# A change to a kernel

A Trainium2 kernel in Tile. Each change is traced through the code before it is run; then its result is given, and at the end why.

## The inputs

From the reference program:

~~~python
D_MODEL = 1024
BATCH = 1
SEQ = 1024
DEPTH = 1
D_MIX = 1024
HG_HEADS = 4
HG_KDIM = 128
HG_VDIM = 128
HG_WIDTH = HG_HEADS * HG_VDIM
HG_CHUNK = 64
SW_HEADS = 4
SW_HDIM = 64
SW_WIDTH = SW_HEADS * SW_HDIM
SW_PATTERNS = ((128, 1), (512, 4), (2048, 16))
SW_BLOCK = 128
RK_HEADS = 4
RK_HDIM = 64
RK_WIDTH = RK_HEADS * RK_HDIM
RK_DECAY_LORA = 64
RK_AAA_LORA = 64
RK_MV_LORA = 32
RK_GATE_LORA = 128
RK_GN_EPS = 64e-5
HG_IN = 4 * HG_WIDTH
SW_IN = 3 * SW_WIDTH
RK_IN = 3 * RK_WIDTH + RK_DECAY_LORA + RK_AAA_LORA + RK_GATE_LORA
N_IN = HG_IN + SW_IN + RK_IN
D_FF = 2816
CONV_W = 3
PLE_DIM = 256
NORM_EPS = 1e-6
kernel_name = 'hymba_style_hgrn2_dilated_rwkv7_hybrid'
~~~

The reference program's inputs, by name, type and shape:

~~~text
x: float32 [1, 1024, 1024]
p: float32 [1, 1, 1024, 256]
w_in: float32 [1, 1024, 3840]
w_out: float32 [1, 1024, 1024]
norm_mix_g: float32 [1, 1024]
norm_ffn_g: float32 [1, 1024]
norm_ple_g: float32 [1, 1024]
final_norm_g: float32 [1024]
hgrn_lower_bounds: float32 [1, 512]
hgrn_gnorm_g: float32 [1, 512]
rwkv_mu: float32 [1, 1024]
rwkv_w0: float32 [1, 256]
rwkv_w2: float32 [1, 64, 256]
rwkv_a0: float32 [1, 256]
rwkv_a2: float32 [1, 64, 256]
rwkv_g2: float32 [1, 128, 256]
rwkv_k_k: float32 [1, 256]
rwkv_k_a: float32 [1, 256]
rwkv_r_k: float32 [1, 4, 64]
rwkv_ln_w: float32 [1, 256]
rwkv_ln_b: float32 [1, 256]
rwkv_v0: float32 [0, 256]
rwkv_v1: float32 [0, 256, 32]
rwkv_v2: float32 [0, 32, 256]
ffn_up: float32 [1, 1024, 5632]
ffn_conv_w: float32 [1, 3, 5632]
ffn_conv_b: float32 [1, 5632]
ffn_down: float32 [1, 2816, 1024]
ple_proj: float32 [1, 256, 1024]
ple_gate: float32 [1, 1024, 1024]
~~~

## The kernel

This version passes the check below. Parts that the changes do not touch are left out, as marked.

~~~python
import math
from contextlib import ExitStack
from itertools import chain
import numpy as np
import concourse.bass as bass
import concourse.tile as tile
from concourse import mybir
F32 = mybir.dt.float32
F32R = mybir.dt.float32r
U8 = mybir.dt.uint8
AF = mybir.ActivationFunctionType
ALU = mybir.AluOpType
AX = mybir.AxisListType
PSUM = bass.MemoryType.PSUM
P = 128
T = 1024
HT = 512
ND = 8
NFF = 22
EPS = 1e-6
GN_EPS = 64e-5
EXP_M05 = math.exp(-0.5)
PC_MIX, PC_FFN, PC_PLE, PC_FIN = 0, 8, 16, 24
PC_LB, PC_GN, PC_MU = 32, 36, 40
PC_W0, PC_A0, PC_KK, PC_KA, PC_RK, PC_LNW, PC_LNB = 48, 50, 52, 54, 56, 58, 60
PC_CW, PC_CB = 62, 62 + 132
PC_LORA = PC_CB + 44
PC_G2 = PC_LORA + 256
NPC = PC_G2 + 256
CC_ID, CC_BONE, CC_MSK, CC_Q, CC_HG, CC_RU = 0, 128, 256, 512, 640, 640 + 9 * 128
NC0 = 640
NCC = CC_RU + 128
# ... lines 33 to 37 left out
    same = (pp // 64) == (ff // 64)
# ... lines 39 to 55 left out
def interleave(order, streams):
    live = dict(streams)
    while live:
        for s in order:
            if s in live and next(live[s], STOP) is STOP:
                del live[s]
def handover(a, b, steps=14):
    for _ in range(steps):
        next(a)
        yield
    for i, _ in enumerate(b):
        if i == 1:
            for _ in a:
                yield
        yield
STOP = object()
class Trunk:
    def __init__(self, tc, a, out, dbg=None, stop=None):
        self.tc, self.nc, self.a, self.out = tc, tc.nc, a, out
        self.dbg = dbg or {}
        self.stop = stop
        self.uid = 0
    def nm(self, s):
        self.uid += 1
        return f"{s}_{self.uid}"
    def load_w(self, src):
        nc = self.nc
        raw = self.wpool.tile([P, 1024], F32, tag="wraw", name=self.nm("wraw"), bufs=2)
        nc.sync.dma_start(raw, src)
        return self.split_w(raw)
    WB = 6
    def split2(self, src, eng):
        nc = self.nc
        hi = self.wpool.tile([P, HT], F32R, tag="whi", name=self.nm("whi"), bufs=self.WB)
        self.cast = nc.scalar.copy(hi, src).ins
        lo = self.wpool.tile([P, HT], F32R, tag="wlo", name=self.nm("wlo"), bufs=self.WB)
        eng.tensor_tensor(lo, src, hi.bitcast(F32), ALU.subtract)
        return hi, lo
    def split_w(self, raw):
        parts = []
        for b in (0, 1):
            self.uid += 1
            parts.append(self.split2(raw[:, b * HT:(b + 1) * HT], self.nc.gpsimd if self.uid % 2 else self.nc.vector))
        def w(k):
            hi, lo = parts[k // 4]
            s = slice((k % 4) * P, (k % 4 + 1) * P)
            return hi[:, s], lo[:, s]
        return w
    def mm3(self, ps, w, x, first, last, halves=(0, 1)):
        nc = self.nc
        (wh, wl), (xh, xl) = w, x
        for hf in halves:
            nc.tensor.matmul(ps[hf], wh, xh[hf], start=first, stop=False)
        for hf in halves:
            nc.tensor.matmul(ps[hf], wh, xl[hf], start=False, stop=False)
        for hf in halves:
            nc.tensor.matmul(ps[hf], wl, xh[hf], start=False, stop=last)
    def dense(self, ps, w, X, ks, halves=(0, 1)):
        ks = list(range(ks)) if isinstance(ks, int) else ks
        for k in ks:
            self.mm3(ps, w(k), X[k], k == ks[0], k == ks[-1], halves)
    def xall(self):
        X = [({}, {}) for _ in range(ND)]
        for h in (1, 0):
            for k in range(ND):
                X[k][0][h] = self.xpool[h].tile([P, HT], F32R, tag=f"xh{k}", name=self.nm("xh"), bufs=1)
                X[k][1][h] = self.xpool[h].tile([P, HT], F32R, tag=f"xl{k}", name=self.nm("xl"), bufs=1)
        return X
    def split_x(self, dst, hf, src, alt=0):
        nc = self.nc
        hi, lo = dst
        nc.scalar.copy(hi[hf], src)
        eng = nc.gpsimd if alt else nc.vector
        eng.tensor_tensor(lo[hf], src, hi[hf].bitcast(F32), ALU.subtract)
    def rstd_bcast(self, acc, scale, eps, mxp):
        nc = self.nc
        ps, pb = mxp if isinstance(mxp, (tuple, list)) else (mxp.tile([P, n], F32, tag="mx", name=self.nm("ps_ss")) for n in (4, HT))
        return self.rstd_spread(self.rstd(ps, (acc,), scale, eps), pb)
    def rstd(self, ps, accs, scale=1.0 / 1024, eps=EPS):
        nc = self.nc
        for i, acc in enumerate(accs):
            n = acc.shape[1] // P
            pi = ps[:, n * i:n * i + n]
            for tb in range(n):
                nc.tensor.matmul(pi[:, tb:tb + 1], acc[:, tb * P:(tb + 1) * P], self.ones, start=True, stop=True)
            r = self.spool.tile([P, n], F32, tag="rst", name=self.nm("rst"), bufs=2)
            if i == 0:
                nc.vector.tensor_scalar(r, pi, scale, eps, ALU.mult, ALU.add)
            else:
                nc.vector.scalar_tensor_tensor(r, pi, scale, rl, ALU.mult, ALU.add)
            rl = r
        r2 = self.spool.tile([P, n], F32, tag="rst2", name=self.nm("rst2"), bufs=2)
        nc.gpsimd.tensor_tensor(r2, r, self.mhalf[:, :n], ALU.pow)
        return r2
    def rstd_spread(self, r2, pb):
        nc = self.nc
        for tb in range(r2.shape[1]):
            nc.tensor.matmul(pb[:, tb * P:(tb + 1) * P], r2[:, tb:tb + 1].broadcast_to([P, P]), self.ident,
                             start=True, stop=True, is_transpose=True)
        return pb
    def spread2(self, pb, r, n):
        for tb in range(n):
            for h in (0, 1):
                self.nc.tensor.matmul(pb[64 * h:64 * h + 64, tb * P:(tb + 1) * P],
                                      r[:, 2 * tb + h:2 * tb + h + 1].broadcast_to([P, 64]), self.ident,
                                      start=True, stop=True)
    def sq_acc(self, acc, src, first):
        nc = self.nc
        if first:
            nc.scalar.activation(acc, src, AF.Square)
        else:
            t = self.spool.tile([P, HT], F32, tag="sqt", name=self.nm("sqt"), bufs=2)
            nc.scalar.activation(t, src, AF.Square)
            nc.vector.tensor_tensor(acc, acc, t, ALU.add)
    def norm_apply(self, pb, h, g0, hf, X, pool=None):
        nc = self.nc
        for k in range(ND):
            t = (pool or self.spool).tile([P, HT], F32, tag="sqt", name=self.nm("nrm"), bufs=4 if pool else 2)
            nc.vector.scalar_tensor_tensor(t, h(k), self.par[:, g0 + k:g0 + k + 1], pb, ALU.mult, ALU.mult)
            self.split_x(X[k], hf, t, alt=k % 2)
    def build(self):
        tc, nc = self.tc, self.nc
        with ExitStack() as st:
            e = st.enter_context
            self.cpool = e(tc.tile_pool(name="const", bufs=1))
            self.spool = e(tc.tile_pool(name="small", bufs=2))
            self.wpool = e(tc.tile_pool(name="w", bufs=2))
            self.zpool = e(tc.tile_pool(name="z", bufs=1, space=bass.MemoryType.DRAM))
# ... lines 184 to 190 left out
            with tc.tile_pool(name="keep", bufs=1) as keep:
# ... lines 192 to 194 left out
            e(self.pool("edge", side="right")).tile([P, 40], F32, name="edge")
# ... lines 196 to 200 left out
            self.pxp = emb.enter_context(self.pool("px", side="right"))
            pb = self.phase_out(hp, mix[0], emb)
            self.ffn_norm(1, pb)
            psm.close()
            for n, ks in (("p6", range(4)), ("p5", range(4, ND))):
                self.TX[n] = [[self.xpool[1].tile([P, HT], F32R, tag=f"x{c}{k}", name=f"t{n}{c}{k}", bufs=1) for c in "hl"]
# ... lines 207 to 215 left out
    def pool(self, name, **kw):
        return self.tc.tile_pool(name=name, reuse_waits="tile", **{"bufs": 1, **kw})
    def slot(self, s):
        return self.slots.tile([P, T], F32, tag="slot", name=self.nm(s), bufs=self.NSLOT)
    def setup(self):
        nc = self.nc
        cp = self.cpool
        self.par = cp.tile([P, NPC], F32, name="par")
        self.cst = cp.tile([P, NC0], F32, name="cst")
# ... lines 225 to 228 left out
        self.cmask = cp.tile([P, NCC - NC0], U8, name="cmask")
        self.umask = self.cmask[:, CC_RU - NC0:CC_RU - NC0 + P]
        few = cp.tile([P, 8], F32, name="few")
# ... lines 232 to 236 left out
        self.mhalf = cp.tile([P, 16], F32, name="mhalf")
        nc.vector.memset(self.mhalf, -0.5)
        self.omm = cp.tile([P, 8], F32, name="omm")
    def load_params(self):
        nc = self.nc
        nc.sync.dma_start(self.cst, self.a["cst"][:, :NC0])
        nc.gpsimd.dma_start(self.par[:, PC_LORA:], self.a["par"][:, PC_LORA:])
        nc.gpsimd.tensor_scalar(self.omm, self.par[:, PC_MU:PC_MU + 8], -1.0, 1.0, ALU.mult, ALU.add)
    def load_masks(self, tp):
        t = tp.tile([P, NCC - NC0], F32, name="ctmp")
        self.nc.gpsimd.dma_start(t, self.a["cst"][:, NC0:])
        self.nc.gpsimd.tensor_copy(self.cmask, t)
    def hgmask(self, l):
        o = CC_HG - NC0 + l * P
        return self.cmask[:, o:o + P]
    def proj(self, j):
        ps = self.early.pop(j, None)
        if ps is None:
            w = self.load_w(self.a["w_in"][j])
            ps = self.dps.tile([P, T], F32, tag="dp", name=self.nm("dp"))
            self.dense({0: ps[:, :HT], 1: ps[:, HT:]}, w, self.X, ND)
        return ps
    def scale(self, ps, r):
        self.nc.vector.tensor_tensor(ps, ps, r, ALU.mult)
    def phase_mix(self):
        nc, tc = self.nc, self.tc
        self.mix_norm()
        with tc.tile_pool(name="slots", bufs=1) as slots:
# ... lines 265 to 269 left out
        with tc.tile_pool(name="hg", bufs=1) as slots, tc.tile_pool(name="sw", bufs=1) as sp:
# ... lines 271 to 273 left out
            self.swmask = sp.tile([P, T], F32, name="swmask")
            nc.scalar.dma_start(self.swmask, self.a["swm"])
            A = handover(self.hgrn_head(0), self.hgrn_head(2))
            B = handover(self.hgrn_head(1), self.hgrn_head(3))
# ... lines 278 to 281 left out
    TURNS = [i * 33 // 22 for i in range(23)]
    def mix_norm(self):
        nc = self.nc
        X = self.xall()
        self.X = X
        self.R = self.keep.tile([P, T], F32, name="rstd")
# ... lines 288 to 291 left out
        with self.tc.tile_pool(name="st", bufs=1) as sp:
            dummy = sp.tile([P, 1], F32, name="dummy")
            nc.scalar.activation(dummy, self.ones, AF.Square)
            nc.sync.dma_start(self.par[:, :PC_LORA], self.a["par"][:, :PC_LORA])
            xs = [[sp.tile([P, 2, HT], F32, name=f"x{k}_{hf}") for k in range(4)] for hf in (0, 1)]
            xT = self.a["xT"].rearrange("(a two) p t -> a p two t", two=2)
            raws = {}
            for hf, sl in enumerate(halves):
                raws[hf] = self.wpool.tile([P, 1024], F32, tag="wraw", name=self.nm("wraw"), bufs=2)
# ... lines 301 to 305 left out
            self.early = {j: self.dps.tile([P, T], F32, tag="dp", name=self.nm("dp")) for j in (0, 1)}
            self.early[2] = ps0.tile([P, T], F32, name="dp2")
            for hf, sl in enumerate(halves):
                acc = sp.tile([P, HT], F32, tag="sacc", name=self.nm("acc"), bufs=2)
                for k in range(ND):
                    x = xs[hf][k // 2][:, k % 2, :]
                    hi, lo = X[k][0][hf], X[k][1][hf]
                    nc.scalar.activation(hi, x, AF.Copy, scale=g[:, k:k + 1])
                    nc.vector.scalar_tensor_tensor(lo, x, g[:, k:k + 1], hi.bitcast(F32), ALU.mult, ALU.subtract)
                    for j in (0, 1):
                        self.mm3({hf: self.early[j][:, sl]}, w[j](k), X[k], k == 0, k == ND - 1, (hf,))
                    t = sp.tile([P, HT], F32, tag="ssq", name=self.nm("ssq"), bufs=4) if k else acc
# ... lines 318 to 320 left out
                pb = self.rstd_bcast(acc, 1.0 / 1024, EPS, [ps0.tile([P, n], F32, tag="n", name=self.nm("ps_ss"), bufs=2)
                                                            for n in (4, HT)])
                nc.scalar.copy(self.R[:, sl], pb)
                if hf == 0:
                    w[2] = self.load_w(self.a["w_in"][2])
                self.dense({hf: self.early[2][:, sl]}, w[2], X, ND, halves=(hf,))
    def project_rest(self, js):
        nc = self.nc
        for j in js:
            ps = self.proj(j)
            t = self.keep.tile([P, T], F32, tag="zst", name=self.nm("zst"), bufs=2)
# ... lines 332 to 337 left out
            d = self.zpool.tile([P, T], F32, tag=f"z{j}", name=f"z{j}")
            nc.sync.dma_start(d, t)
            self.z[j] = d
    def finish(self, kind, dst, src, r):
        if kind == 2:
            self.nc.vector.tensor_tensor(dst, src, r, ALU.mult)
        else:
            self.scale(src, r)
            self.nc.scalar.activation(dst, src, AF.Sigmoid)
        if kind in (1, 3):
            self.nc.vector.tensor_tensor(dst, dst, src, ALU.mult)
    def project_late(self, js):
        nc = self.nc
        for j in js:
            w = self.load_w(self.a["w_in"][j])
            t = self.keep.tile([P, T], F32, tag="zst", name=self.nm("zst"), bufs=2)
            d = self.zpool.tile([P, T], F32, tag=f"z{j}", name=f"z{j}")
            kind = (j - 8) % 4 if j < 24 else 2
            turn = j < 24 and kind < 3
            for hf in (0, 1):
                ps = self.mxp.tile([P, HT], F32, tag="mx", name=self.nm("zp"))
# ... lines 359 to 369 left out
    def zload(self, j, pool_slot, eng=None):
        t = pool_slot("zl")
        (eng or self.nc.sync).dma_start(t, self.z[j])
        return t
    def mix_in(self, j, ti, name, slot=None):
        nc = self.nc
        ps = self.proj(j)
        self.scale(ps, self.R)
        t = (slot or self.slot)(name)
        nc.scalar.activation(t, ps, AF.Copy, scale=self.omm[:, ti:ti + 1])
        nc.vector.scalar_tensor_tensor(t[:, 1:], ps[:, :T - 1], self.par[:, PC_MU + ti:PC_MU + ti + 1],
                                       t[:, 1:], ALU.mult, ALU.add)
        return t
    def rwkv(self):
# ... lines 384 to 390 left out
        for p in (0, 1):
            d = {}
            with tc.tile_pool(name=f"pre{p}", bufs=1) as tp:
# ... lines 394 to 396 left out
            with tc.tile_pool(name=f"rk{p}", bufs=1) as rp:
# ... lines 398 to 405 left out
    FILL = (6, 4, 4, 4)
    def rwkv_prep(self, p, tp, lt, d):
        nc, par = self.nc, self.par
        def tr(name):
            return tp.tile([P, T], F32, tag="tr", name=self.nm(name), bufs=8)
        def col(c):
            return par[:, c + p:c + p + 1]
# ... lines 413 to 419 left out
        nc.scalar.activation(sq, k, AF.Square, scale=col(PC_KK))
        pss = mxp.tile([P, 16], F32, tag="mx", name=self.nm("kks"))
        for tb in range(8):
            nc.tensor.matmul(pss[:, 2 * tb:2 * tb + 2], sq[:, tb * P:(tb + 1) * P], self.bone2, start=True, stop=True)
        r1 = self.spool.tile([P, 16], F32, tag="kr1", name=self.nm("kr1"), bufs=1)
        nc.vector.tensor_scalar(r1, pss, 1e-24, None, ALU.max)
        r2 = self.spool.tile([P, 16], F32, tag="kr2", name=self.nm("kr2"), bufs=1)
        nc.gpsimd.tensor_tensor(r2, r1, self.mhalf, ALU.pow)
        w, a = tr("w"), tr("a")
        for hf in (0, 1):
            sl = slice(hf * HT, (hf + 1) * HT)
            ps = mxp.tile([P, HT], F32, tag="mx", name=self.nm("lo"))
            nc.tensor.matmul(ps, par[0:64, PC_LORA + p * P:PC_LORA + (p + 1) * P], lt[0:64, sl], start=True, stop=True)
            nc.scalar.activation(w[:, sl], ps, AF.Sigmoid, bias=col(PC_W0))
            ps = mxp.tile([P, HT], F32, tag="mx", name=self.nm("lo"))
            nc.tensor.matmul(ps, par[64:128, PC_LORA + p * P:PC_LORA + (p + 1) * P], lt[64:128, sl], start=True, stop=True)
            nc.scalar.activation(a[:, sl], ps, AF.Sigmoid, bias=col(PC_A0))
        nc.scalar.activation(w, w, AF.Exp, scale=-EXP_M05)
# ... lines 438 to 452 left out
        for hf in (0, 1):
            sl = slice(hf * HT, (hf + 1) * HT)
            pb = mxp.tile([P, HT], F32, tag="mx", name=self.nm("kkb"))
            self.spread2(pb, r2[:, 8 * hf:8 * hf + 8], 4)
            nc.vector.scalar_tensor_tensor(kkn[:, sl], k[:, sl], col(PC_KK), pb, ALU.mult, ALU.mult)
        ar = self.slots.tile([P, 16, 2, 64], F32, tag="rk_ar", name=self.nm("ar"), bufs=1)
        def c3(t):
            return t.rearrange("p (c i) -> p c i", i=64)
        g3, kk3 = c3(gam), c3(kkn)
        be, kh = self.slot("bhat"), self.slot("khat")
# ... lines 463 to 473 left out
        gC = self.spool.tile([P, 16], F32, tag="gC", name=self.nm("gC"), bufs=1)
# ... lines 475 to 478 left out
        for hf in (0, 1):
            sl = slice(hf * HT, (hf + 1) * HT)
            pb = mxp.tile([P, HT], F32, tag="mx", name=self.nm("bon"))
# ... lines 482 to 484 left out
    def block_diag(self, pool, name, src, eng):
        if (pool, name) not in self.bd:
            t = pool.tile([P, 4, 2, 64], F32, tag=name, name=self.nm(name), bufs=1)
            self.nc.gpsimd.memset(t, 0.0)
            self.bd[(pool, name)] = t
        t = self.bd[(pool, name)]
        for h in (0, 1):
            q = slice(64 * h, 64 * h + 64)
            (eng.copy if eng is self.nc.scalar else eng.tensor_copy)(t[q, :, h, :], src[q])
        return t
    QUADS = tuple((slice(64 * h, 64 * h + 64), 64 * h) for h in (0, 1))
    def by_head(self, out, *terms):
        for i, (w, o, x) in enumerate(terms):
            for q, c in self.QUADS:
                self.nc.tensor.matmul(out[q], w[q, o + c:o + c + 64], x[q], start=i == 0, stop=i == len(terms) - 1)
    def rwkv_scores(self, p, tp, d):
# ... lines 501 to 504 left out
        for g in range(4):
            cs = slice(4 * g, 4 * g + 4)
            ps = mxp.tile([P, 4, 64], F32, tag="mx", name=self.nm("sc"))
# ... lines 508 to 512 left out
    def rwkv_inverse(self, p, tp, d):
        nc = self.nc
        zs = self.zpool.tile([P, T], F32, tag=f"scz{p}", name=f"scz{p}")
        nc.sync.dma_start(zs, d["sc"].rearrange("p c i -> p (c i)"))
        At = tp.tile([64, 32, 32], F32, tag="tr", name=self.nm("At"), bufs=8)
# ... lines 518 to 522 left out
        Tb = tp.tile([64, 32, 32], F32, tag="tr", name=self.nm("Tb"), bufs=8)
        nc.gpsimd.memset(Tb, 0.0)
        nc.gpsimd.memset(Tb.rearrange("p a b -> p (a b)")[:, 0:1024:33], 1.0)
        tmp = tp.tile([64, 1024], F32, tag="tr", name=self.nm("Tt"), bufs=8)
# ... lines 527 to 532 left out
        Ub = tp.tile([64, 32, 32], F32, tag="tr", name=self.nm("Ub"), bufs=8)
        nc.vector.tensor_copy(Ub, Tb.rearrange("p i c -> p c i"))
        for nm, t, q in (("T", Tb, nc.sync), ("U", Ub, nc.scalar)):
            z = self.zpool.tile([64, T], F32, tag=f"{nm}z{p}", name=f"{nm}z{p}")
            q.dma_start(z, t.rearrange("p i c -> p (i c)"))
            c = self.slots.tile([P, 16, 32], F32, tag=f"rk_{nm}", name=self.nm("Tc"), bufs=1)
# ... lines 539 to 542 left out
    def rwkv_main(self, p, rp, sg, d):
        y = self.slot("y")
        y3 = y.rearrange("p (c v) -> p c v", v=64)
        S = None
        d.update(y=y, y3=y3)
        for g in range(4):
            S = self.rwkv_group(p, g, rp, d, y3, S)
            if g == 2:
                self.rwkv_norm(p, sg, d, 0)()
    def rwkv_norm(self, p, sg, d, hf):
        nc, mxp, par = self.nc, self.mxp, self.par
        y, y3 = d["y"], d["y3"]
        def col(c):
            return par[:, c + p:c + p + 1]
        sl, cs = slice(hf * HT, (hf + 1) * HT), slice(8 * hf, 8 * hf + 8)
        y, y3 = y[:, sl], y3[:, cs, :]
        if hf == 0:
            d["o"] = self.keep.tile([P, T], F32, tag="oc", name=self.nm("oc"), bufs=2)
        o = d["o"][:, sl]
        mean = self.spool.tile([P, 8], F32, tag="kr1", name=self.nm("gnm"), bufs=1)
# ... lines 563 to 566 left out
        var = self.spool.tile([P, 8], F32, tag="kr2", name=self.nm("gnv"), bufs=1)
        nc.vector.tensor_reduce(var, o.rearrange("p (c v) -> p c v", v=64), AX.X, ALU.add)
        nc.vector.tensor_scalar(var, var, 1.0 / 64, GN_EPS, ALU.mult, ALU.add)
        rs = self.spool.tile([P, 8], F32, tag="kr3", name=self.nm("gnr"), bufs=1)
        nc.gpsimd.tensor_tensor(rs, var, self.mhalf[:, :8], ALU.pow)
        nc.vector.tensor_tensor(y3, y3, rs.unsqueeze(2).broadcast_to([P, 8, 64]), ALU.mult)
        def finish():
            pt = mxp.tile([P, HT], F32, tag="mx", name=self.nm("yt"))
            for c in range(4):
                nc.tensor.transpose(pt[:, c * P:(c + 1) * P], y[:, c * P:(c + 1) * P], self.ident)
            nc.vector.tensor_scalar(o, pt, col(PC_LNW), col(PC_LNB), ALU.mult, ALU.add)
            nc.vector.tensor_tensor(o, o, d["bv"][:, sl], ALU.add)
            pg = mxp.tile([P, HT], F32, tag="mx", name=self.nm("pg"))
            nc.tensor.matmul(pg, par[:, PC_G2 + p * P:PC_G2 + (p + 1) * P], sg[:, sl], start=True, stop=True)
            nc.vector.tensor_tensor(o, o, pg, ALU.mult)
            if hf:
                self.o[6 + p] = d["o"]
                self.dump(f"o{6 + p}", d["o"])
        return finish
    def dump(self, name, t):
        if name in self.dbg:
            self.nc.sync.dma_start(self.dbg[name], t)
    def rwkv_group(self, p, g, rp, d, y3, S):
# ... lines 590 to 592 left out
        def c3(t):
            return t.rearrange("p (c i) -> p c i", i=64)[:, cs, :]
        def rt(name, shape, bufs=1):
            return rp.tile(shape, F32, tag=name, name=self.nm(name), bufs=bufs)
# ... lines 597 to 605 left out
        add = self.bd[(rp, "add")]
# ... lines 607 to 611 left out
        RB = rt("rb", [P, 4, 256])
        Kt = rt("kt", [P, 4, P])
        Vt = rt("vt", [P, 4, 64])
        for src, dst in ((abf, Xr[:, :, 0:128]), (bbf, RB[:, :, 128:256]), (kbf, Kt)):
            pt = mxp.tile([P, 4, P], F32, tag="mx", name=self.nm("pt"))
# ... lines 617 to 619 left out
        pt = mxp.tile([P, 2, P], F32, tag="mx", name=self.nm("pt"))
# ... lines 621 to 627 left out
        AB = rt("ABt", [P, 4, P])
        AK = rt("AKt", [P, 4, P])
        RK = rt("RKt", [P, 4, P])
        def spread(dst, src, m, eng):
            eng.tensor_tensor(dst.rearrange("p u (h i) -> p u h i", i=64),
                              src.unsqueeze(2).broadcast_to([P, 4, 2, 64]),
                              msk[:, m, :, :].unsqueeze(1).broadcast_to([P, 4, 2, 64]), ALU.mult)
# ... lines 635 to 641 left out
        Y = rt("Y", [P, 4, P])
        py = mxp.tile([P, 4, P], F32, tag="mx", name=self.nm("py"))
# ... lines 644 to 646 left out
        ps = mxp.tile([P, 4, 64], F32, tag="mx", name=self.nm("sc"))
        for u in range(4):
            for q, _ in self.QUADS:
                nc.tensor.matmul(ps[q, u, :], c3(d["be"])[q, u, :], ar[q, 4 * g + u, 1, :], start=True, stop=True)
        spread(RB[:, :, 0:128], ps, 1, nc.vector)
        ps = mxp.tile([P, 4, 2, 64], F32, tag="mx", name=self.nm("sc"))
# ... lines 653 to 657 left out
        pu = mxp.tile([P, 4, P], F32, tag="mx", name=self.nm("pu"))
# ... lines 659 to 661 left out
        pk = mxp.tile([P, 4, 64], F32, tag="mx", name=self.nm("pk"))
# ... lines 663 to 665 left out
        X = rt("X", [P, 4, 192])
        for hh in (0, 1):
            px = mxp.tile([P, 2, 192], F32, tag="mx", name=self.nm("px"))
# ... lines 669 to 671 left out
        GM = rt("GM", [P, 4, 256])
        addf = add.rearrange("p u a h i -> p u (a h i)")
        for hh in (0, 1):
            pg = mxp.tile([P, 2, 256], F32, tag="mx", name=self.nm("pgm"))
# ... lines 676 to 678 left out
        N = rt("N", [P, 4, 64])
        pn = mxp.tile([P, 4, 64], F32, tag="mx", name=self.nm("pn"))
# ... lines 681 to 683 left out
        py = mxp.tile([P, 4, 64], F32, tag="mx", name=self.nm("pyo"))
        for u in range(4):
# ... lines 686 to 690 left out
            elif c < 15:
                Sn = rt("S", [P, 64], bufs=3)
                pS = mxp.tile([P, 64], F32, tag="mx", name=self.nm("pS"))
# ... lines 694 to 697 left out
            S = Sn
# ... lines 699 to 704 left out
    def hgrn_setup(self):
# ... lines 706 to 708 left out
        e = sp.tile([P, 4], F32, tag="lbe", name="lbe", bufs=1)
        nc.vector.tensor_tensor(e, lb, lb, ALU.subtract)
        nc.scalar.activation(e, e, AF.Exp)
        s = sp.tile([P, 4], F32, tag="lbs", name="lbs", bufs=1)
        nc.vector.reciprocal(s, e)
        nc.vector.tensor_tensor(s, s, e, ALU.mult)
        self.lb = self.cpool.tile([P, 4], F32, name="lb")
        nc.vector.tensor_tensor(self.lb, s, s, ALU.subtract)
        self.olb = self.cpool.tile([P, 4], F32, name="olb")
        nc.vector.tensor_scalar(self.olb, self.lb, -1.0, 1.0, ALU.mult, ALU.add)
    def hgrn_head(self, h):
        nc, mxp, par, spool = self.nc, self.mxp, self.par, self.spool
        j0 = 8 + 4 * h
        def view(t, off, *dims):
            return bass.AP(t.tensor, t.offset + off, [t.ap[0], *dims])
# ... lines 724 to 733 left out
        S = self.slot("hS")
        nc.gpsimd.memset(S[:, HT:], 0.0)
        S3 = [S[:, a:a + HT].rearrange("p (c i) -> p c i", i=P) for a in (0, HT)]
        def mask(l):
            return self.hgmask(l).unsqueeze(1).broadcast_to([P, 4, P])
# ... lines 739 to 741 left out
        for i in (0, 1):
            sc = mxp.tile([P, 4, P], F32, tag="mx", name=self.nm("hsc"))
# ... lines 744 to 747 left out
        def blocks(l):
            n = 1 << (l - 1)
            return n, HT // n, ([HT + n, 2], [2 * n, 256 // n], [1, n])
        def keys(l):
            n, nb, half = blocks(l)
            ks = spool.tile([P, HT], F32, tag="sqt", name=self.nm("ks"), bufs=2)
            nc.scalar.copy(view(ks, 0, [n, 2], [2 * n, nb // 2], [1, n]), view(k, 0, *half))
            return ks
        ks = keys(1)
        yield
        for l in range(1, 8):
            n, nb, half = blocks(l)
            qq = view(qt, 0, *half)
            sc = mxp.tile([P, 4, P], F32, tag="mx", name=self.nm("hsc"))
# ... lines 762 to 780 left out
        V = self.slot("hV")
        for hf in (0, 1):
            pt = mxp.tile([P, HT], F32, tag="mx", name=self.nm("vt"))
# ... lines 784 to 787 left out
        for hf in (0, 1):
            pt = mxp.tile([P, HT], F32, tag="mx", name=self.nm("vt"))
# ... lines 790 to 793 left out
        st = self.slot("hst")
        def at(cc, swap=False):
            c = (4 + cc if cc < 4 else 7 - cc) ^ (4 if swap else 0)
            return slice(c * P, (c + 1) * P)
        for hf in (0, 1):
            pk = mxp.tile([P, 4, P], F32, tag="mx", name=self.nm("hkv"))
# ... lines 800 to 817 left out
        for hf in (0, 1):
            po = mxp.tile([P, 4, P], F32, tag="mx", name=self.nm("hpo"))
# ... lines 820 to 830 left out
        ss = spool.tile([P, 8], F32, tag="hss", name=self.nm("hss"))
        nc.vector.tensor_reduce(ss, sq.rearrange("p (c v) -> p c v", v=P), AX.X, ALU.add)
        nc.vector.tensor_scalar(ss, ss, 1.0 / P, EPS, ALU.mult, ALU.add)
        rs = spool.tile([P, 8], F32, tag="hrs", name=self.nm("hrs"))
# ... lines 835 to 838 left out
        for hf in (0, 1):
            sl = slice((1 - hf) * HT, (2 - hf) * HT)
            pt = mxp.tile([P, HT], F32, tag="mx", name=self.nm("vt"))
# ... lines 842 to 869 left out
    def swa_load(self, sp, p):
        d = {"p": p}
        for i, n in enumerate("qkv"):
            d[n] = self.zload(24 + 3 * p + i, lambda n: sp.tile([P, T], F32, tag="sslot", name=self.nm(n), bufs=4),
                              self.nc.gpsimd)
        return d
    def swa_values_in(self, d):
        nc, vc = self.nc, d["v"]
        V = self.sp.tile([P, T], F32, tag="sslot", name=self.nm("sV"), bufs=4)
        for hf in (0, 1):
            pt = self.mxp.tile([P, HT], F32, tag="mx", name=self.nm("vt"))
            for c in range(4):
                nc.tensor.transpose(pt[:, c * P:(c + 1) * P], vc[:, hf * HT + c * P:hf * HT + (c + 1) * P], self.ident)
            nc.scalar.copy(V[:, hf * HT:(hf + 1) * HT], pt)
        d["V"] = V.rearrange("p (b c) -> p b c", c=P)
    HEADS = slice(0, 64), slice(64, 128)
    def swa_scores(self, sp, d, qb):
        nc = self.nc
        qi, nk = qb % 4, (qb + 1) * P
        if qi == 0:
            d["den"] = sp.tile([P, 16], F32, tag="sden", name=self.nm("sden"), bufs=2)
        den = d["den"]
        pq = [self.dps.tile([P, T], F32, tag="dp", name=self.nm("swq")) for _ in self.HEADS]
# ... lines 893 to 897 left out
        for h in (0, 1):
            lg = sp.tile([P, T], F32, tag="lg", name=self.nm("lg"), bufs=4)
# ... lines 900 to 907 left out
    def swa_turn(self, sp, qb, den, lgs):
        nc, nk, pT = self.nc, (qb + 1) * P, []
        for lg in lgs:
            t = sp.tile([P, T], F32, tag="pT", name=self.nm("pT"), bufs=2)
            pT.append(t)
            for b in range(0, nk, HT):
                w = min(HT, nk - b)
                pt = self.mxp.tile([P, HT], F32, tag="mx", name=self.nm("swt"))
                for kb in range(w // P):
                    nc.tensor.transpose(pt[:, kb * P:(kb + 1) * P], lg[:, b + kb * P:b + (kb + 1) * P], self.ident)
                (nc.vector.tensor_copy if b else nc.scalar.copy)(t[:, b:b + w], pt[:, :w])
        return qb, den, pT
    def swa_values(self, sp, d, qb, den, pT):
        nc = self.nc
        if qb == 0:
            d["o"] = self.keep.tile([P, T], F32, tag="zst", name=self.nm("ob"), bufs=2)
        o = d["o"]
        po = self.mxp.tile([P, P], F32, tag="mx", name=self.nm("swo"))
# ... lines 926 to 932 left out
    def swa_out(self, d, qb, o, den):
        nc, k = self.nc, 4 + d["p"]
        pd = self.mxp.tile([P, HT], F32, tag="mx", name=self.nm("swd"))
        self.spread2(pd, den, 4)
        os = slice((qb - 3) * P, (qb + 1) * P)
        nc.vector.tensor_tensor(o[:, os], o[:, os], pd, ALU.mult)
        if qb == 7:
            self.o[k] = o
            self.dump(f"o{k}", o)
            self.o_split(k)
    def o_split(self, k):
        if self.O is None:
            self.done.append(k)
            return
        for hf in (0, 1):
            self.split_x(self.O[k], hf, self.o[k][:, hf * HT:(hf + 1) * HT], alt=hf)
    def phase_out(self, hp, x0, emb):
        nc = self.nc
        self.h = [hp.tile([P, T], F32, name=f"h{k}") for k in range(ND)]
        self.hd = [[self.zpool.tile([P, HT], F32, tag=f"hd{k}_{hf}", name=f"hd{k}_{hf}") for hf in (0, 1)] for k in range(ND)]
        for k in range(ND):
            nc.scalar.dma_start(self.h[k], self.a["xT"][k])
        acc = hp.tile([P, HT], F32, name="acc")
        turns = [(0, (0, 1)), (1, (0, 1)), *((m, (0,)) for m in range(2, ND)), *((m, (1,)) for m in range(2, ND))]
        ws = [self.load_w(self.a["w_out"][m]) for m, _ in turns[:2]]
        def rows(m, halves):
            ps = self.dps.tile([P, T], F32, tag="dp", name=self.nm("dp"))
# ... lines 960 to 974 left out
        pb = self.rstd_bcast(acc, 1.0 / 1024, EPS, self.mxp)
# ... lines 976 to 979 left out
        self.ped = [self.zpool.tile([P, T], F32, tag=f"pe{m}", name=f"pe{m}") for m in range(ND)]
# ... lines 981 to 992 left out
        pb = self.rstd_bcast(acc, 1.0 / 1024, EPS, self.mxp)
        self.ffn_first()
        for m in range(5):
            self.embed(m, pw, px, self.dps.tile([P, T], F32, tag="dp", name=self.nm("dp")))
        self.pe_in = (pw, px)
        return pb
    def embed(self, m, pw, px, ps):
        s = slice(m * P, (m + 1) * P)
        for k in (0, 1):
            (wh, wl), (xh, xl) = pw[k], px[k]
            self.mm3({0: ps[:, :HT], 1: ps[:, HT:]}, (wh[:, s], wl[:, s]),
                     ({0: xh[:, :HT], 1: xh[:, HT:]}, {0: xl[:, :HT], 1: xl[:, HT:]}), k == 0, k == 1)
        t = self.wpool.tile([P, T], F32, tag="wraw", name=self.nm("pst"), bufs=2)
        self.nc.scalar.copy(t, ps)
        self.nc.scalar.dma_start(self.ped[m], t)
    def tile16(self, i, dt):
        return self.t16.tile([P, HT], dt, tag=f"t{i}", name=self.nm(f"t{i}"), bufs=1)
    def pe_load(self, raws, dst, pool, src, k):
        raw = raws.tile([P, T], F32, tag="praw", name=self.nm("praw"), bufs=2)
        self.nc.sync.dma_start(raw, self.a[src][k])
        hi, lo = (pool.tile([P, T], F32R, name=self.nm(n)) for n in ("peh", "pel"))
        for c in (slice(0, HT), slice(HT, T)):
            self.nc.scalar.copy(hi[:, c], raw[:, c])
            self.nc.vector.tensor_tensor(lo[:, c], raw[:, c], hi[:, c].bitcast(F32), ALU.subtract)
        dst.append((hi, lo))
    def mul(self, *jobs):
        nc = self.nc
        for k in range(4):
            s = slice(k * P, (k + 1) * P)
            for part in range(3):
                for ps, w, X, start in jobs:
                    nc.tensor.matmul(ps, w[part == 2][:, s], X[k][part == 1], start=start and k == part == 0,
                                     stop=k == 3 and part == 2, skip_group_check=not start)
    def banks(self, tag):
        return self.fps.tile([P, T], F32, tag=tag, name=self.nm("b" + tag), bufs=2)
    def load_up(self, j):
        t = self.ep.tile([P, T], F32, tag="raw", name=self.nm("raw"), bufs=4)
        self.nc.sync.dma_start(t, self.a["ffn_up"][j])
        return t
    def op_tiles(self, pool, *names):
        for n in names:
            self.TX[n] = [[pool.tile([P, HT], F32R, name=f"t{n}{p}{k}") for p in "hl"] for k in range(4)]
    def op_split(self, n, k, src):
        hi, lo = self.TX[n][k]
        self.nc.scalar.copy(hi, src)
        self.nc.vector.tensor_tensor(lo, src, hi.bitcast(F32), ALU.subtract)
    def ffn_norm(self, hf, pb):
        def steps():
            for k in (0, 1, 2, 3, 4, 5, 6, 7) if hf == 0 else (0, 4, 1, 5, 2, 6, 3, 7):
                t = self.h[k][:, hf * HT:(hf + 1) * HT]
                self.nc.vector.scalar_tensor_tensor(t, t, self.par[:, PC_FFN + k:PC_FFN + k + 1], pb, ALU.mult, ALU.mult)
                if hf == 0:
                    self.op_split("p2" if k >= 4 else "p1", k % 4, t)
                yield
        return steps() if hf == 0 else list(steps())
    def ffn_first(self):
        self.units = [{"f": f} for f in range(NFF)]
        for d in self.units[:2]:
            d["raw"], d["rav"] = self.load_up(d["f"]), self.load_up(NFF + d["f"])
        for d in self.units[:2]:
            d["w1"] = self.split2(d["raw"][:, :HT], self.nc.vector)
    def ffn_operands(self, hs, up, emb):
        nc, h = self.nc, self.h
        V, G = nc.vector, nc.gpsimd
# ... lines 1057 to 1062 left out
        def t4(k):
            V.scalar_tensor_tensor(B21[k], us[k], -1.0, B21[k], ALU.mult, ALU.subtract)
        for k in range(4):
            V.tensor_tensor(B11[k], B11[k], B12[k], ALU.subtract)
            us[k] = self.spool.tile([P, HT], F32, tag="sqt", name=self.nm("nu"), bufs=2)
# ... lines 1068 to 1094 left out
    def keep_first(self, d):
        d["e"] = self.ep.tile([P, HT], F32, tag="e", name=self.nm("e"), bufs=2)
        self.nc.scalar.copy(d["e"], d["G"][:, :HT])
    def phase_up(self):
        nc, par, ep, cv, TX = self.nc, self.par, self.ep, self.cv, self.TX
        V, G = nc.vector, nc.gpsimd
        NK = NFF // 2
        self.gz = {n: [self.zpool.tile([P, HT], F32, tag=f"g{n}{k}", name=f"g{n}{k}") for k in range(NK)]
                   for n in ("b11", "b21", "b22", "t7", "u", "t4", "t5")}
        ncw = self.cpool.tile([P, 3 * NFF], F32, name="ncw")
# ... lines 1105 to 1107 left out
        def sums(d):
            a11, a12 = d["raw"][:, :HT], d["raw"][:, HT:]
            a21, a22 = d["rav"][:, :HT], d["rav"][:, HT:]
            s7 = ep.tile([P, HT], F32, tag="s7", name=self.nm("s7"), bufs=1)
            V.tensor_tensor(s7, a11, a21, ALU.add)
            s6 = ep.tile([P, HT], F32, tag="s6", name=self.nm("s6"), bufs=2)
            V.tensor_tensor(s6, s7, a22, ALU.add)
            V.tensor_tensor(a21, a21, a22, ALU.add)
            d["s"] = {"3": s6, "4": a22, "5": a21, "6": s6, "7": s7, "2": a12}
        def w(d, n):
            if n == "3":
                V.tensor_tensor(d["s"]["3"], d["s"]["3"], d["s"]["2"], ALU.add)
            return self.split2(d["s"][n], V if n in "7" else G)
        def unit(d, prev):
# ... lines 1122 to 1139 left out
            if new:
                d["G"] = self.banks("g")
                jobs.append((d["G"][:, :HT], ws["1"], TX["p1"], True))
            if jobs:
                self.mul(*jobs)
# ... lines 1145 to 1149 left out
            if "V" not in d:
                d["V"] = self.banks("v")
            jobs = [(d["V"][:, :HT], ws["6"], TX["p6"], True)]
            if prev:
                jobs.append((prev["V"][:, :HT], ws["4"], TX["p4"], False))
            self.mul(*jobs)
            d["v"] = cv.tile([P, HT], F32, tag="v", name=self.nm("v"), bufs=2)
            V.tensor_tensor(d["v"], d["e"], d["V"][:, :HT], ALU.add)
            if prev:
                V.tensor_tensor(prev["V"][:, :HT], prev["V"][:, :HT], prev["e"], ALU.add)
                conv(prev, 1)
                gate(prev)
            jobs = [(d["G"][:, HT:], ws["5"], TX["p5"], True)]
            if new:
                jobs.append((d["G"][:, :HT], ws["2"], TX["p2"], False))
            self.mul(*jobs)
            x = cv.tile([P, HT], F32, tag="x", name=self.nm("x"), bufs=1)
            V.tensor_tensor(x, d["e"], d["G"][:, HT:], ALU.add)
            self.mul((d["V"][:, :HT], ws["7"], TX["p7"], False))
            V.tensor_tensor(d["V"][:, HT:], x, d["V"][:, :HT], ALU.add)
        def conv(d, part):
# ... lines 1171 to 1173 left out
            t = cv.tile([P, T], F32, tag="cg" if part == 0 else "ct", name=self.nm("ct"), bufs=2 - part)
            cw = [ncw[:, i * NFF + f:i * NFF + f + 1] if part else par[:, PC_CW + i * 44 + j:PC_CW + i * 44 + j + 1]
                  for i in range(3)]
            nc.scalar.activation(t, u, AF.Identity, bias=par[:, PC_CB + j:PC_CB + j + 1], scale=cw[2])
            V.scalar_tensor_tensor(t[:, 1:], u[:, :T - 1], cw[1], t[:, 1:], ALU.mult, ALU.add)
            V.scalar_tensor_tensor(t[:, 2:], u[:, :T - 2], cw[0], t[:, 2:], ALU.mult, ALU.add)
# ... lines 1180 to 1182 left out
        def gate(d):
# ... lines 1184 to 1194 left out
            t5, u, t4 = (cv.tile([P, HT], F32, tag=n, name=self.nm(n)) for n in ("t5", "u", "t4"))
# ... lines 1196 to 1206 left out
        ws = {n: w(prev, n) for n in "34"}
        self.mul((prev["G"][:, HT:], ws["3"], TX["p3"], False))
        V.tensor_tensor(prev["G"][:, HT:], prev["G"][:, HT:], prev["v"], ALU.add)
        conv(prev, 0)
        self.mul((prev["V"][:, :HT], ws["4"], TX["p4"], False))
        V.tensor_tensor(prev["V"][:, :HT], prev["V"][:, :HT], prev["e"], ALU.add)
        conv(prev, 1)
        gate(prev)
    def phase_down(self, ple):
        nc = self.nc
        V, G = nc.vector, nc.gpsimd
        NK = NFF // 2
# ... lines 1219 to 1221 left out
        h0 = [hp[0].tile([P, HT], F32, name=f"h2_{k}_0") for k in range(4)]
        h1 = self.h1 = [hp[0].tile([P, 2, HT], F32, name=f"h2_{k}_1") for k in range(2)]
        wst = self.wst = ple.enter_context(self.pool("ws", side="right"))
        xs = [self.tile16(i, F32) for i in range(6)]
        S = {k: self.tile16(6 + k, F32) for k in (0, 1)}
# ... lines 1227 to 1229 left out
        for k in range(2, NK):
            S[k] = xl.tile([P, HT], F32, name=f"sr{k}")
        hp.append(ple.enter_context(self.pool("h3")))
        h0 += [hp[1].tile([P, HT], F32, name=f"h2_{k}_0") for k in range(4, ND)]
        h1 += [hp[1].tile([P, 2, HT], F32, name=f"h2_{k}_1") for k in range(2, 4)]
        h = [[h0[k], h1[k // 2][:, k % 2, :]] for k in range(ND)]
        W1 = [wa.tile([P, HT], F32, name=f"wa{k}") for k in range(NK)]
        W2 = [wa.tile([P, HT], F32, name=f"wb{k}") for k in range(NK)]
        def block(k, r, c):
            return wd[2 * k + c - 1][:, (r - 1) * HT:r * HT]
        def op_p1(k):
            nc.sync.dma_start(S[k], block(k, 1, 1))
            return S[k]
        def op_p7(k):
            nc.sync.dma_start(W1[k], block(k, 2, 1))
            V.tensor_tensor(S[k], S[k], W1[k], ALU.add)
            return S[k]
        def op_p6(k):
            nc.sync.dma_start(W2[k], block(k, 2, 2))
            V.tensor_tensor(S[k], S[k], W2[k], ALU.add)
            return S[k]
        def op_p5(k):
            V.tensor_tensor(W1[k], W1[k], W2[k], ALU.add)
            return W1[k]
        def op_p4(k):
            return W2[k]
        def op_p2(k):
            t = wst.tile([P, HT], F32, tag="ws", name=self.nm("ws"), bufs=4)
            nc.sync.dma_start(t, block(k, 1, 2))
            V.tensor_tensor(S[k], S[k], t, ALU.add)
            return t
        def op_p3(k):
            return S[k]
        self.ix = 0
        def run(op, z, hook={}):
            bs = [self.banks(n) for n in "gv"]
            ps = [b[:, c:c + HT] for b in bs for c in (0, HT)]
            for k in range(NK):
# ... lines 1268 to 1276 left out
                wt = self.split2(op(k), V)
                nc.scalar.copy(xh, x)
                V.tensor_tensor(xl, x, xh.bitcast(F32), ALU.subtract)
                for part in range(3):
# ... lines 1281 to 1285 left out
        def into(ps, *where):
            def one(t, m, op):
                return lambda: V.tensor_tensor(t, t, ps[m], op)
            todo.extend(one(h[4 * (r - 1) + m][c - 1], m, op) for m in range(4) for r, c, op in where)
        def reload(i):
            def go():
                for k in (2 * i, 2 * i + 1):
                    for hf in (0, 1):
                        nc.sync.dma_start(h[k][hf], self.hd[k][hf])
            return go
        ADD, SUB = ALU.add, ALU.subtract
# ... lines 1297 to 1307 left out
        for hf in (0, 1):
            for k in range(ND):
                for i in (0, 1):
                    self.X[k][i][hf] = xp[hf].tile([P, HT], F32R, name=self.nm("xh"))
        into(run(op_p3, "b22", {4: lambda: list(self.ple_norm(0))}), (1, 2, ADD))
        for go in todo:
            go()
    def ple_norm(self, hf):
        acc = self.wst.tile([P, HT], F32, tag="ws", name=self.nm("acc"), bufs=4)
        for i, m in enumerate((4, 5, 6, 7, 0, 1, 2, 3)):
            self.sq_acc(acc, self.h[m][hf], i == 0)
        yield
        b = self.banks("g")
        r = self.rstd(b[:, 0:4], (acc,))
        yield
        self.norm_apply(self.rstd_spread(r, b[:, HT:]), lambda k: self.h[k][hf], PC_PLE, hf, self.X)
    def phase_ple(self, ple):
        nc = self.nc
        V = nc.vector
        pp = ple.enter_context(self.pool("ple"))
        shared = 3
        Q = 256
        def first_half(acc):
            b = self.banks("g")
            r = self.rstd(b[:, 0:4], (acc,))
            yield
            pb = self.rstd_spread(r, b[:, HT:])
            for m in range(ND):
                t = pp.tile([P, HT], F32, tag="ot", name=self.nm("ot"), bufs=3)
                V.scalar_tensor_tensor(t, self.h[m][0], self.par[:, PC_FIN + m:PC_FIN + m + 1], pb, ALU.mult, ALU.mult)
                (nc.sync if m % 2 else nc.scalar).dma_start(self.out[m][:, :HT], t)
        def quarter(c, accs):
            q = slice(c * Q, (c + 1) * Q)
            b = self.banks("vg"[c])
            r = self.rstd(b[:, 0:4], [a[:, q] for a in accs])
            yield
            b2 = self.banks("vg"[1 - c])
            pb = self.rstd_spread(r, b2[:, HT:HT + Q])
            pc = self.spool.tile([P, Q], F32, tag="sqt", name=self.nm("pc"), bufs=2)
            nc.scalar.copy(pc, self.rstd_spread(r, b2[:, :Q]))
            for m in (4, 5, 0, 6, 7, 1, 3, 2):
                if m == 6:
                    yield
                t = self.h[m][1][:, q]
                if m < shared:
                    nc.gpsimd.tensor_tensor(t, t, pc, ALU.mult)
                else:
                    V.scalar_tensor_tensor(t, t, self.par[:, PC_FIN + m:PC_FIN + m + 1], pb, ALU.mult, ALU.mult)
                if m in (5, 7, 1, 2):
                    k = m // 2
                    o = self.out[2 * k:2 * k + 2].rearrange("m p t -> p m t")
                    (nc.scalar if c and k % 2 else nc.sync).dma_start(o[:, :, HT + c * Q:HT + (c + 1) * Q], self.h1[k][:, :, q])
        def gate(m, hf, ps, t, pe, q=slice(0, HT)):
            hm = self.h[m][hf]
            nc.scalar.activation(t[:, q], ps, AF.Sigmoid)
            V.tensor_tensor(t[:, q], t[:, q], pe[:, q], ALU.mult)
            V.tensor_tensor(hm[:, q], hm[:, q], t[:, q], ALU.add)
        side = self.ple_norm(1)
        for hf in (0, 1):
            sl = slice(hf * HT, (hf + 1) * HT)
            acc = pp.tile([P, HT], F32, tag="acc", name=self.nm("acc")) if hf == 0 else \
                self.wst.tile([P, HT], F32, tag="ws", name=self.nm("acc"), bufs=4)
            for m in range(ND):
                w = self.load_w(self.a["ple_gate"][m])
                pe = pp.tile([P, HT], F32, tag="pe", name=self.nm("pe"), bufs=3)
                nc.sync.dma_start(pe, self.ped[m][:, sl])
                pair = self.banks("vg"[m % 2])
                ps = pair[:, :HT]
                t = pp.tile([P, HT], F32, tag="gt", name=self.nm("gt"), bufs=2)
                if hf and m == ND - 1:
# ... lines 1378 to 1381 left out
                if hf and m < shared:
                    hm = self.h[m][hf]
                    nc.scalar.activation(hm, hm, AF.Copy, scale=self.par[:, PC_FIN + m:PC_FIN + m + 1])
                if m in ((1, 2) if hf else (0, 2, 3)):
                    next(side, None)
            if hf == 0:
                side = first_half(acc)
        sq = self.spool.tile([P, HT], F32, tag="sqt", name=self.nm("sqt"), bufs=2)
        def part(c, ks):
            q = slice(c * Q, (c + 1) * Q)
            for k in ks:
                self.mm3({1: pair[:, c * HT:c * HT + Q]}, w(k), [{1: x[1][:, q]} for x in self.X[k]], k == 0, k == ND - 1, (1,))
        def rest(c):
            q = slice(c * Q, (c + 1) * Q)
            gate(ND - 1, 1, pair[:, c * HT:c * HT + Q], t, pe, q)
            return nc.scalar.activation(sq[:, q], self.h[ND - 1][1][:, q], AF.Square).ins
        part(0, range(ND))
        part(1, range(6))
        square = rest(0)
        ends = [quarter(c, (acc, sq)) for c in (0, 1)]
        next(ends[0])
        part(1, range(6, ND))
        with self.tc.issue_after(square):
            rest(1)
        for e in ends:
            next(e)
        for e in ends:
            list(e)
HG, SW, RK = 0, 2048, 2816
def in_blocks():
    b = [RK + 768, RK + 896]
    for p in (0, 1):
        b += [RK + 256 + p * P, RK + p * P, RK + 512 + p * P]
    for h in range(4):
        b += [HG + 512 + h * P, HG + h * P, HG + 1024 + h * P, HG + 1536 + h * P]
    for p in (0, 1):
        b += [SW + p * P, SW + 256 + p * P, SW + 512 + p * P]
    return b
def col_blocks(w, starts):
    kt = w.shape[0] // P
    w4 = w.reshape(kt, P, w.shape[1])
    return np.ascontiguousarray(np.stack(
        [w4[:, :, s:s + P].transpose(1, 0, 2).reshape(P, kt * P) for s in starts]))
def lay_out(inp):
    f = {k: np.asarray(v) for k, v in inp.items()}
    def cols(v):
        return v.reshape(-1, P).T
# ... lines 1429 to 1449 left out
def kernel(**inputs):
    import concourse.bacc as _bacc
    from concourse.bass_utils import run_bass_kernel_spmd as _run
    nc = _bacc.Bacc("TRN2", target_bir_lowering=False, num_devices=1, dynamic_dma_scratch_size=8192)
    arrays, args = {}, {}
    for name, v in lay_out(inputs).items():
        arrays[f"in_{name}_dram"] = v
        args[name] = nc.dram_tensor(f"in_{name}_dram", v.shape, mybir.dt.from_np(v.dtype), kind="ExternalInput").ap()
    out = nc.dram_tensor("out_0_dram", (ND, P, T), F32, kind="ExternalOutput").ap()
# ... lines 1459 to 1464 left out
~~~

## The check

Each version is built for the chip and then run in the instruction-level simulator with its race detector on. The run must end, and the outputs must be finite and agree with the reference within bounds. A version can fail by a data race, a semaphore race, a deadlock, NaN or inf, wrong values, a read of memory that it has not written, or a refusal by the build. The simulator fills memory that was never written with NaN and refuses most reads of bytes that still belong to an earlier tile. Tile gives a tile its slot at its first write; tiles of one tag take their slots in the order in which the code first writes them, while other ready work may be reordered; a deadlock over slots is found when the kernel is built.

## Change 1, to the kernel above

~~~diff
--- before.py
+++ after.py
@@ -131,22 +131,26 @@
         nc = self.nc
         ps, pb = mxp if isinstance(mxp, (tuple, list)) else (mxp.tile([P, n], F32, tag="mx", name=self.nm("ps_ss")) for n in (4, HT))
         return self.rstd_spread(self.rstd(ps, (acc,), scale, eps), pb)
-    def rstd(self, ps, accs, scale=1.0 / 1024, eps=EPS):
+    def rstd(self, ps, accs, scale=1.0 / 1024, eps=EPS, wait=False):
+        steps = self.rstd_steps(ps, accs, scale, eps)
+        return steps if wait else list(steps)[-1]
+    def rstd_steps(self, ps, accs, scale, eps):
         nc = self.nc
         for i, acc in enumerate(accs):
+            if i:
+                yield
             n = acc.shape[1] // P
             pi = ps[:, n * i:n * i + n]
             for tb in range(n):
                 nc.tensor.matmul(pi[:, tb:tb + 1], acc[:, tb * P:(tb + 1) * P], self.ones, start=True, stop=True)
-            r = self.spool.tile([P, n], F32, tag="rst", name=self.nm("rst"), bufs=2)
             if i == 0:
+                r = self.spool.tile([P, n], F32, tag="rst", name=self.nm("rst"), bufs=2)
                 nc.vector.tensor_scalar(r, pi, scale, eps, ALU.mult, ALU.add)
             else:
-                nc.vector.scalar_tensor_tensor(r, pi, scale, rl, ALU.mult, ALU.add)
-            rl = r
+                nc.vector.scalar_tensor_tensor(r, pi, scale, r, ALU.mult, ALU.add)
         r2 = self.spool.tile([P, n], F32, tag="rst2", name=self.nm("rst2"), bufs=2)
         nc.gpsimd.tensor_tensor(r2, r, self.mhalf[:, :n], ALU.pow)
-        return r2
+        yield r2
     def rstd_spread(self, r2, pb):
         nc = self.nc
         for tb in range(r2.shape[1]):
@@ -1339,12 +1343,14 @@
         def quarter(c, accs):
             q = slice(c * Q, (c + 1) * Q)
             b = self.banks("vg"[c])
-            r = self.rstd(b[:, 0:4], [a[:, q] for a in accs])
+            r = self.rstd(b[:, 0:4], [a[:, q] for a in accs], wait=True)
+            next(r)
             yield
-            b2 = self.banks("vg"[1 - c])
-            pb = self.rstd_spread(r, b2[:, HT:HT + Q])
+            r = list(r)[0]
+            yield
+            pb = self.rstd_spread(r, b[:, HT:HT + Q])
             pc = self.spool.tile([P, Q], F32, tag="sqt", name=self.nm("pc"), bufs=2)
-            nc.scalar.copy(pc, self.rstd_spread(r, b2[:, :Q]))
+            nc.scalar.copy(pc, self.rstd_spread(r, pair[:, HT:HT + Q]) if c else pb)
             for m in (4, 5, 0, 6, 7, 1, 3, 2):
                 if m == 6:
                     yield
@@ -1399,12 +1405,15 @@
         part(1, range(6))
         square = rest(0)
         ends = [quarter(c, (acc, sq)) for c in (0, 1)]
+        for e in ends:
+            next(e)
         next(ends[0])
         part(1, range(6, ND))
         with self.tc.issue_after(square):
             rest(1)
-        for e in ends:
-            next(e)
+        next(ends[0])
+        next(ends[1])
+        next(ends[1])
         for e in ends:
             list(e)
 HG, SW, RK = 0, 2048, 2816
~~~

### Trace

1. The diff, hunk by hunk.
- Hunk 1: `rstd` wraps the generator `rstd_steps`, which yields before the second accumulator. One "rst" tile per call, updated in place. Tags "rst" and "rst2", `bufs=2` each.
- Hunk 2: `quarter` gains a yield and drops `b2`. `pb` goes to `b[:, HT:HT + Q]`. `pc` is copied from `pb` for c=0 and from a spread into `pair[:, HT:HT + Q]` for c=1. PSUM tags "v" and "g", `bufs=2` each.
- Hunk 3: the tail advances both quarters before `part(1, range(6, ND))` and reorders the later `next` calls.

2. Do the other callers still get `r2`? With one accumulator `if i:` never yields, so `list(steps)[-1]` is `r2` after the same instructions. `rstd_bcast`, `ple_norm` and `first_half` emit what they did before.

3. New trace order, with b0 = `banks("v")` and b1 = `banks("g")`:
- `part(0, range(ND))`, `part(1, range(6))`, `rest(0)`.
- `next(ends[0])`: two matmuls into `b0[:, 0:2]` (n = 256/128 = 2), then r0.
- `next(ends[1])`: `b1[:, 0:2]`, then r1.
- `next(ends[0])`: `b0[:, 2:4]` from `sq[:, 0:256]`, r0 in place, r2_0. `list(r)[0]` is r2, the only remaining yield.
- `part(1, 6..7)`, `rest(1)`.
- `next(ends[0])`: spread into `b0[:, 512:768]`, pc0, m = 4, 5, 0.
- `next(ends[1])`: `b1[:, 2:4]` from `sq[:, 256:512]`, r2_1.
- `next(ends[1])`: spreads into `b1[:, 512:768]` and `pair[:, 512:768]`, pc1, m = 4, 5, 0.
- `list(e)`: m = 6, 7, 1, 3, 2 for each quarter.
Each generator gets three `next` calls against three yields, so none runs out.

4. Which tile is `pair`? The last trip is hf=1, m=7, and `"vg"[7 % 2]` is "g". `quarter` reads `pair` from the enclosing scope of `phase_ple`, where it is bound before the generators run. A [P, 1024] f32 tile is 4 KiB, two banks. Two tags with two slots each take 8 banks.

5. Can the PSUM slots deadlock? Old tail: "g" held `pair`, b2 of quarter 0 and b of quarter 1; "v" held b of quarter 0 and b2 of quarter 1. New tail: "g" holds only `pair` and b1, "v" only b0. b1 needs the other "g" slot. Order on "g" in hf=1: pair m=1, then b of `first_half` (the `next(side)` at m=1), pairs m=3, 5, 7. The stores of `first_half` are traced at m=2, so its b has no later reader. Pair m=5 is read last by its `gate`. Both releases depend only on instructions traced before b1's first write. `pair` now lives until the pc1 copy, and no third "g" tile is requested. Lines 1378 to 1381 are left out; no printed line allocates more. No cycle forms.

6. Small tags. "rst": r0 and r1 live together in 2 slots. The old code allocated two per quarter; the in-place update is what keeps the count at 2 under the interleaving. "rst2": r2_0 and r2_1, 2 slots.
"sqt", `bufs=2`: first writes are `sq` (in `rest(0)`), pc0, pc1. pc1 needs a release. pc0 is read until m=2 of `list(ends[0])`, traced after pc1's copy, so the release to check for pc1 is that of `sq`. The last reader of `sq` is the matmul pair into `b1[:, 2:4]`, traced before pc1's copy and dependent on `rest(1)` and VectorE's read of b1 only. pc0 takes the slot of the last `sq_acc` temporary, whose add precedes. The wait is satisfiable.

7. Is every read written first? `acc[:, 256:512]` is now read before `rest(1)`. The separate `sq` for m=7 and the old early read of `acc[:, 0:256]` after `rest(0)` indicate that `acc` holds m=0..6 by the end of the loop; the accumulating lines are among those left out. `rest` writes only `t`, `hm` and `sq`, so `acc` is the same at either point. `sq[:, 256:512]` is written by `rest(1)` and read by the second `next(ends[1])`, traced later. `b[:, 512:768]` is written by two transposes, tb=0 and 1, covering 256 columns before any read.

8. Does the early work break the open accumulation group? `part(1, ...)` accumulates in `pair[:, 512:768]`, the second bank of `pair`, with `start` at k=0 and `stop` at k=7. The Trainium skill, "PSUM — Partial Sum Buffer", states that a first matmul clears the written-bits of only the bank that holds its output. The inserted `start=True` matmuls hit the first banks of b0 and b1, which are other live tiles. The bits of the group survive. Within b1, `start=True` on columns 2:4 clears bits but not data, and columns 0:2 were already consumed.

9. The new write into `pair[:, HT:HT + Q]`. Those bytes hold the c=1 gate logits, read by `nc.scalar.activation(t[:, q], ps, AF.Sigmoid)` in `rest(1)`. The spread is traced after that read on the same tile, so Tile orders the write after it. Data orders it too: the spread needs r2_1, which needs `sq[:, 256:512]`, which follows the sigmoid through `t` and `hm`. The group has stopped at k=7, and `start=True` overwrites.

10. Bank conflicts. For c=0, ScalarE's `nc.scalar.copy(pc, pb)` and VectorE's `scalar_tensor_tensor(..., pb, ...)` now read one bank, the second of b0. The same skill page warns that two engines reading one bank collide. Both accesses are on the single tile b0, and Tile's bank tracker serializes same-bank pairs of two engines within a tile, so m=4 waits for the copy. For c=1 ScalarE reads `pair` and VectorE reads b1, which are different tiles. In each b, VectorE reads the first bank and the spread writes the second, after r2.

11. The in-place `scalar_tensor_tensor(r, pi, scale, r, ...)`. One input is in PSUM, one in SBUF, and the output overlaps `r` exactly, element for element. It follows the VectorE write of `r`, a dependency that Tile tracks on that tile. The value is `pi * scale + r`, which equals the old sum including `eps`. GpSimd reads only `r`, `mhalf` and `pc`, all in SBUF.

12. Values. pc0 and `pb` both carry the spread of r2_0. pc1 and `pb` both carry the spread of r2_1. Stores after m = 5, 7, 1, 2 follow their pairs (4,5), (6,7), (0,1), (3,2). Quarter 1's scaling of `h[7][1]` comes after `rest(1)`, and `issue_after(square)` adds edges only to an earlier instruction.

13. Weighing. No traced step leads to a fault. The riskiest new accesses are the two-engine read of b0's second bank, closed by both reads being on the one tile `b` that Tile tracks by bank, and the overwrite of `pair[:, HT:HT + Q]`, closed by its dependence on `rest(1)`. The tightest slot count is "sqt", closed by the release of `sq` before pc1. The remaining risk lies in the unseen lines 1378 to 1381. The forecast is a pass.

Verdict before the run: it passes the check (chance of passing: 82 in 100).

### Result

The version passed the check. It also gave the right result on a Trainium2 chip.

## Why change 1 passed

A near version deadlocked:

~~~text
DeadlockException: Deadlock detected!
Tile rst_2317_12794 (needed by I-12795, InstTensorScalarPtr from kernel.py::150) is waiting for a slot of tag 'rst' of pool 'small' (bufs=2); all of that tag's slots are held by rst_2314_12785, rst_2316_12790.
If the tiles on a line above must be live at the same time, raise bufs= for their tag or give some of them another tag.
  line 1470, in kernel: with tile.TileContext(nc) as tc:
~~~

From that version to this one:

~~~diff
--- before.py
+++ after.py
@@ -144,10 +144,9 @@
             for tb in range(n):
                 nc.tensor.matmul(pi[:, tb:tb + 1], acc[:, tb * P:(tb + 1) * P], self.ones, start=True, stop=True)
-            r = self.spool.tile([P, n], F32, tag="rst", name=self.nm("rst"), bufs=2)
             if i == 0:
+                r = self.spool.tile([P, n], F32, tag="rst", name=self.nm("rst"), bufs=2)
                 nc.vector.tensor_scalar(r, pi, scale, eps, ALU.mult, ALU.add)
             else:
-                nc.vector.scalar_tensor_tensor(r, pi, scale, rl, ALU.mult, ALU.add)
-            rl = r
+                nc.vector.scalar_tensor_tensor(r, pi, scale, r, ALU.mult, ALU.add)
         r2 = self.spool.tile([P, n], F32, tag="rst2", name=self.nm("rst2"), bufs=2)
         nc.gpsimd.tensor_tensor(r2, r, self.mhalf[:, :n], ALU.pow)
@@ -1350,8 +1349,7 @@
             r = list(r)[0]
             yield
-            b2 = self.banks("vg"[1 - c])
-            pb = self.rstd_spread(r, b2[:, HT:HT + Q])
+            pb = self.rstd_spread(r, b[:, HT:HT + Q])
             pc = self.spool.tile([P, Q], F32, tag="sqt", name=self.nm("pc"), bufs=2)
-            nc.scalar.copy(pc, self.rstd_spread(r, b2[:, :Q]) if c else pb)
+            nc.scalar.copy(pc, self.rstd_spread(r, pair[:, HT:HT + Q]) if c else pb)
             for m in (4, 5, 0, 6, 7, 1, 3, 2):
                 if m == 6:
~~~

The place most likely to break is tag "rst", `bufs=2`, under the new interleaving. `for e in ends: next(e)` now gives each quarter its first `r` before either reaches its second accumulator, so both slots are taken.

The near version allocated `r = self.spool.tile([P, n], F32, tag="rst", ...)` on every trip and read the earlier one as `rl`. Its third tile, `rst_2317_12794`, waits for a slot held by `rst_2314_12785` and `rst_2316_12790`. These are the first `r` of quarters 0 and 1. The message does not name the quarters, but `nm` numbers tiles in trace order: 2314 and 2316 each follow the `banks` call of one quarter, and 2317 is the second `r` of quarter 0. Line 150 of that version is the `scalar_tensor_tensor` that reads `rl`. One is released only after the waiting instruction itself reads it as `rl`. The other is released only by quarter 1's second step, which needs a fourth "rst" tile, first written after the third. The build found this and produced no program.

The rule is Tile's slot rule: a tag needs a slot per live tile, in first-write order; the message states the first half, that tiles live at the same time need more `bufs` or another tag. The kernel before the change had those lines too, but each quarter ran `rstd` without a yield, so only two were live.

The passing version allocates under `if i == 0:` and updates in place with `scalar_tensor_tensor(r, pi, scale, r, ALU.mult, ALU.add)`. That makes two tiles for two slots.

The trace in hindsight. Step 6 decided it: "the in-place update is what keeps the count at 2 under the interleaving", which is exactly what the near version lacked. One clause of step 11 is false: GpSimd also reads `t`, a slice of `self.h[m][1]`, in `nc.gpsimd.tensor_tensor(t, t, pc, ALU.mult)`. That tile is in SBUF too, so the conclusion of the step stands. Steps 5 and 7 rested on left-out lines: that they allocate no further "g" tile, and that `acc` holds m=0..6 when the loop ends. The build without deadlock settles the slot doubts on "g" and "sqt". The simulator pass and the right result on the chip support the early read of `acc`, the shared read of b0's second bank in step 10 and the overwrite of `pair[:, HT:HT + Q]` in step 9.

To carry over. When a change interleaves two calls of a helper by making it a generator, count the tiles of each tag that are live at each yield against `bufs`. Include any tile that is freed only by an instruction that itself needs a new slot of the same tag.
